# A change to a kernel

A Trainium2 kernel in raw Bass. Each change is traced through the code before it is run; then its result is given, and at the end why.

## The inputs

From the reference program:

~~~python
D_MODEL = 1024
BATCH = 1
SEQ = 512
DEPTH = 2
GRID_W = 64
CTX_LEN = 256
ROPE_BASE = 10000.0
Q_BLOCK = 128
EPS = 1e-6
MLA_HEADS = D_MODEL // 128
MLA_NOPE = 64
MLA_ROPE = 32
MLA_QK = MLA_NOPE + MLA_ROPE
MLA_V = 64
Q_LORA = 3 * D_MODEL // 8
KV_LORA = D_MODEL // 4
MLA_IN = Q_LORA + KV_LORA + MLA_ROPE
CONV_CH = D_MODEL // 2
CONV_K = 31
EVEN_IN = MLA_IN + 2 * CONV_CH
EVEN_OUT = MLA_HEADS * MLA_V + CONV_CH
RW_N = 64
RW_HEADS = D_MODEL // 128
RW_DIM = RW_HEADS * RW_N
DECAY_LORA = 64
ICLR_LORA = 64
GATE_LORA = 128
SHIFT_K = 3
RW_IN = 3 * RW_DIM + 2 * DECAY_LORA + 2 * ICLR_LORA + GATE_LORA
GN_EPS = 64e-5
NA_HEADS = D_MODEL // 128
NA_DIM = 64
WIN_H = 8
WIN_W = 16
NA_IN = 3 * NA_HEADS * NA_DIM
ODD_IN = RW_IN + NA_IN
ODD_OUT = RW_DIM + NA_HEADS * NA_DIM
N_EXPERTS = 16
D_EXPERT = D_MODEL
EC_FACTOR = 2
N_HEADS = 16
HEAD_DIM = D_MODEL // N_HEADS
HD = N_HEADS * HEAD_DIM
ROT_DIM = HEAD_DIM // 4
ROPE_THETA = 500000.0
N_KV_GROUPS = 2
CMP_LEN = 32
def setup_inputs(seed=0):
    out = dict(first_inputs(seed))
    for name, value in second_inputs(seed + 1).items():
        if name != "x":
            out[name + "_2"] = value
    return out
def setup_inputs(seed=0):
    import zlib
    import numpy as np
    out = dict(_drawn_inputs(seed))
    spreads = {}
    factors = {'norm1_g': 3.21,
     'mla_q_norm': 8.0,
     'mla_kv_norm': 7.194,
     'mla_q_g': 8.0,
     'mla_k_g': 8.0,
     'cv_dw_b': 5.405,
     'cv_ln_g': 4.174,
     'cv_ln_b': 8.0,
     'rw_w2': 4.635,
     'rw_k_k': 4.117,
     'rw_k_a': 3.308,
     'rw_r_k': 2.944,
     'rw_gn_g': 5.622,
     'rw_gn_b': 8.0,
     'na_q_g': 8.0,
     'na_k_g': 8.0,
     'na_rpb': 6.93,
     'a_norm_2': 4.938,
     'a_b_f_2': 2.942,
     'a_q_gain_2': 8.0,
     'a_k_gain_2': 7.623,
     'kv_norm_2': 8.0,
     'kc_pe_2': 8.0,
     'vc_pe_2': 63.198,
     'kc_gain_2': 8.0,
     'ks_gain_2': 8.0,
     'kw_gain_2': 8.0,
     'b_norm_2': 8.0,
     'b_b_gate_2': 49.39,
     'b_q_gain_2': 8.0,
     'f_norm_2': 2.744,
     'f_conv_b_2': 5.716}
    for name, (base, spread) in spreads.items():
        noise = np.random.default_rng([zlib.crc32(name.encode()), seed]).standard_normal(out[name].shape)
        drawn = base * np.exp(spread * noise) if base else spread * noise
        out[name] = __import__('jax').numpy.asarray(drawn.astype(out[name].dtype))
    for name, factor in factors.items():
        out[name] = (out[name] * factor).astype(out[name].dtype)
    return out
~~~

## The kernel

This version passes the check below. Parts that the changes do not touch are left out, as marked.

~~~python
from collections import namedtuple
from contextlib import ExitStack
import concourse.bass as bass
import numpy as np
from concourse import mybir
F32 = mybir.dt.float32
F32R = mybir.dt.float32r
I32 = mybir.dt.int32
ALU = mybir.AluOpType
ACT = mybir.ActivationFunctionType
AX_X = mybir.AxisListType.X
P = 128
D = 1024
# ... lines 14 to 18 left out
NT = LT + CT
TOK = SEQ + CTX
# ... lines 21 to 75 left out
def modulation(nc, cT, padded, select4, ada_w, ada_b, modT, ident, first=(), rest=()):
    W, HK, NL, G = 512, 2, 8, 32
    NCH, STEPS = 2, KD // HK
    PER = D // W
    pieces = [(n, g) for n in range(NCH) for g in range(STEPS)]
    wv = ada_w.rearrange("(g k p) n -> g p k n", p=P, k=HK)
    with Stage(nc) as st:
# ... lines 83 to 101 left out
        turned = st.sem("mod_turned")
# ... lines 103 to 128 left out
        def _(pe):
# ... lines 130 to 144 left out
            for c, (n, g) in enumerate(pieces):
# ... lines 146 to 148 left out
                for k in range(HK):
                    for half in range(PER):
                        c0 = (PER * k + half) * G
# ... lines 152 to 189 left out
class Ahead:
    NAMES = ["landed0", "landed1", "landed2", "landed3", "bias_landed", "used", "sums_kept", "summed", "kept", "stored"]
    def __init__(self, nc, ctx, mods, groups, before, sums=None, per=4):
        self.nc, self.before, self.mods, self.per = nc, before, mods, per
# ... lines 194 to 199 left out
        self.b, self.rows = mods["b"], mods["rows"]
# ... lines 201 to 210 left out
    def load(self, eng, s):
        c, g = s // 4, s % 4
        layer, c0 = self.where[c]
# ... lines 214 to 219 left out
        for i, (layer, c0) in enumerate(self.groups):
# ... lines 221 to 227 left out
    def partial(self, pe, c, ps):
# ... lines 229 to 233 left out
        for g in range(4):
            pe.wait_ge(self.landed[g], 16 * (done + 1))
            for k in range(2):
                c0 = 32 * (g % 2 * 2 + k)
# ... lines 238 to 250 left out
    def keep_partial(self, act, c, ps):
# ... lines 252 to 255 left out
        self.nc.scalar.activation(self.part, ps[c % 2][:, :], ACT.Copy).then_inc(self.sums_kept, 1)
    def keep_total(self, act, c, ps):
        act.wait_ge(self.summed, self.before + c + 1)
        self.nc.scalar.activation(self.sums[self.slot(c), c % 4, :], ps[2 + c % 2][0:2, :], ACT.Copy).then_inc(self.kept, 1)
# ... lines 260 to 271 left out
    def store(self, sp, chunks):
        a, n = chunks[0], len(chunks)
        layer, c0 = self.where[a]
# ... lines 275 to 298 left out
        turned = st.sem("turned")
# ... lines 300 to 403 left out
def linear(nc, h, K, w, jobs, RING=3, whole=None, low_from=None, beside=(), mod=None, then=None, early=None, residual=None):
# ... lines 405 to 414 left out
    before = [sum(len(units(p)) for p in pieces[:c]) for c in range(len(pieces) + 1)]
    with Stage(nc) as st:
# ... lines 417 to 449 left out
        def _(pe):
            u = 0
            for c, piece in enumerate(pieces):
                job, a, b = piece
                pe.wait_ge(split, c + 1)
                for unit in units(piece):
                    if u >= NB:
                        pe.wait_ge(kept, u - NB + 1)
                    if job[0] == "tok":
# ... lines 459 to 462 left out
                        cols = slice(t * P, (t + 1) * P)
                    else:
                        f, (r0, r1) = unit
                        out = ps[u % NB][:, 0:r1 - r0]
                        cols = slice(r0, r1)
# ... lines 468 to 496 left out
        def _(dve):
# ... lines 498 to 505 left out
            for i, t in enumerate(whole_tiles):
                cols = slice(t * P, (t + 1) * P)
# ... lines 508 to 529 left out
def normed_linear(nc, x, segments, h, w, jobs, ident, heads=(), RING=3, beside=(), early=None, arrived=None, guest=None):
    hh, hl = h
    PW, NB, HK, HD = 256, 4, KD // 2, 64
# ... lines 533 to 546 left out
    before = [sum(len(units(p)) for p in pieces[:c]) for c in range(len(pieces) + 1)]
    with Stage(nc) as st:
# ... lines 549 to 554 left out
        wide = [P, max([z[1] for z in shapes], default=1), max([z[2] for z in shapes], default=1)]
# ... lines 556 to 565 left out
        normed, turned = st.sem("normed"), st.sem("turned")
# ... lines 567 to 605 left out
        def _(pe):
# ... lines 607 to 619 left out
            for c, piece in enumerate(pieces):
                job, a, b = piece
                pe.wait_ge(split, c + 1)
                for unit in units(piece):
                    if u >= NB:
                        pe.wait_ge(kept, u - NB + 1)
                    if job[0] == "tok":
# ... lines 627 to 630 left out
                        cols = slice(t * P, (t + 1) * P)
                    else:
# ... lines 633 to 635 left out
                        cols = slice(r0, r1)
# ... lines 637 to 651 left out
        def _(act):
# ... lines 653 to 670 left out
            def rows_hi_part(i):
                t = tiles[i]
                gain, shift = column[t]
                cols = slice(t * P, (t + 1) * P)
                for half in range(2):
                    ks = slice(half * HK, (half + 1) * HK)
                    if shift is not None:
                        act.wait_ge(moved, 2 * i + half + 1)
                        nc.scalar.activation(hh[:, ks, cols], part[:, half], ACT.Copy).then_inc(rows_hi, 1)
# ... lines 680 to 719 left out
        def _(dve):
# ... lines 721 to 735 left out
            def shifted_lo(j):
                ks, cols = slice(j % 2 * HK, (j % 2 + 1) * HK), slice(tiles[j // 2] * P, (tiles[j // 2] + 1) * P)
                dve.wait_ge(rows_hi, j + 1)
                tt(hl[:, ks, cols], part[:, j % 2], hh[:, ks, cols].bitcast(F32), ALU.subtract).then_inc(rows_split, 1)
            def rows_lo_part(i):
                t = tiles[i]
                gain, shift = column[t]
                cols = slice(t * P, (t + 1) * P)
# ... lines 744 to 791 left out
            def head_rope(c):
                if c in roped:
# ... lines 794 to 796 left out
                    for y in range(2):
                        ws, other = slice(y * 8, y * 8 + 8), slice(8 - y * 8, 16 - y * 8)
# ... lines 799 to 849 left out
def product_norm(nc, parts, w, x, early, bufs, gain, nT, ffn, side):
    (oh, ol), (hh, hl) = parts, nT
    wh, wl, xn, row = bufs
    HK, NL, NC = KD // 2, 2, 4
    wv = w.rearrange("(g k p) n -> g p k n", p=P, k=HK)
    chunks = [(c0, g) for c0 in (0, 512) for g in range(2)]
    with Stage(nc) as st:
# ... lines 857 to 862 left out
        summed, kept = st.sem("rows_summed"), st.sem("rows_kept")
        squared, total, root_ready = st.sem("squared"), st.sem("squares_added"), st.sem("root_ready")
        eps_ready, row_landed = st.sem("eps_ready"), st.sem("gain_landed")
        normed, turned = st.sem("rows_normed"), st.sem("halves_turned")
# ... lines 867 to 870 left out
        def _(sp):
            for c in range(NL, NC):
                c0, g = chunks[c]
                sp.wait_ge(split, HK + c - NL)
                sp.dma_start(land[:, c % NL, :, :], wv[g][:, :, c0:c0 + 512]).then_inc(landed[c % NL], 16)
# ... lines 876 to 915 left out
        def _(act):
# ... lines 917 to 935 left out
            for c in range(NC):
# ... lines 937 to 941 left out
                for k in range(HK if c == 0 else 0):
                    nc.scalar.activation(wh[:, 0, k, :], land[:, 0, k, :], ACT.Copy).then_inc(hi_ready, 1)
                if c:
                    nc.scalar.activation(wh[:, c % NL, :, :], land[:, c % NL, :, :], ACT.Copy).then_inc(hi_ready, 1)
            for t in range(LT):
                square(t, 0)
            for c in range(ffn.AHEAD):
                act.wait_ge(ffn.early.landed[c], 16)
                nc.scalar.activation(ffn.wh[:, c, :], ffn.early.land[:, c, :], ACT.Copy).then_inc(ffn_hi, 1)
# ... lines 951 to 1018 left out
def head_norm(nc, z, tiles, heads, dim, gain, pre=None, rope=None, scale=1.0, mod=None, pieces=()):
    n = len(tiles)
    with Stage(nc) as st:
# ... lines 1022 to 1060 left out
        def _(dve):
# ... lines 1062 to 1079 left out
            if rope:
                rtiles, c0, halves, w, cos, sin = rope
                W = halves * 2 * w
# ... lines 1083 to 1101 left out
def turn(nc, jobs, ident, split=False, rows=None, beside=(), early=None):
    with Stage(nc) as st:
        ps = [st.ps(f"turn_ps{i}", [P, 512]) for i in range(4)]
        turned = st.sem("turned")
# ... lines 1106 to 1110 left out
        def _(sp):
            if early is not None and rows is not None:
                early.load_first(sp)
            if rows is not None:
                sp.wait_ge(*rows)
# ... lines 1116 to 1134 left out
        def _(act):
            for u, (srcs, dst, _) in enumerate(jobs if split else ()):
                act.wait_ge(turned, u + 1)
                m, c = srcs[0].shape[1], sum(s.shape[0] for s in srcs)
                nc.scalar.activation(dst[0], ps[u % 4][0:m, 0:c], ACT.Copy).then_inc(hi_ready, 1)
# ... lines 1140 to 1152 left out
def turn_stacks(nc, jobs, ident, ahead=(), ahead_landed=None):
    with Stage(nc) as st:
# ... lines 1155 to 1157 left out
        turned = st.sem("turned")
# ... lines 1159 to 1184 left out
        def _(act):
            for u, (src, hi, _) in enumerate(jobs):
                act.wait_ge(turned, u + 1)
                nc.scalar.activation(hi, ps[u % 4][:, 0:src.shape[1] * P], ACT.Copy).then_inc(hi_ready, 1)
# ... lines 1189 to 1198 left out
def paired_attention(nc, groups, ident, early=None, spare=None, bias_landed=None, beside=None):
# ... lines 1200 to 1215 left out
    with Stage(nc) as st:
# ... lines 1217 to 1223 left out
        sm = st.sb("prob_sum", [P, SM])
# ... lines 1225 to 1234 left out
        turned = st.sem("probs_turned")
# ... lines 1236 to 1254 left out
        def _(pe):
# ... lines 1256 to 1270 left out
            def values(c):
# ... lines 1272 to 1283 left out
                for j in range(steps):
                    for y in range(2):
                        i = 2 * c + y
                        mm = nc.tensor.matmul(out[64 * y:64 * y + 64, 0:P], units[i][2][j], pT[:, i % ST, j * P:(j + 1) * P],
                                              start=(fresh and not opening and j == 0), stop=(last and j == steps - 1),
                                              skip_group_check=True)
# ... lines 1290 to 1303 left out
        def _(act):
            def copy(i):
                if i >= ST:
                    act.wait_ge(summed, (i - ST) // 2 + 1)
                for k in range(first[i], first[i + 1]):
                    _, a, b = chunks[k]
                    act.wait_ge(turned, k + 1)
                    nc.scalar.activation(pT[:, i % ST, a:b], pt[k % 2][:, 0:b - a], ACT.Copy).then_inc(tkept, 1)
# ... lines 1312 to 1463 left out
def conv_norm(nc, acc, outT, gain, bias, ident, copy, early):
    W = 4 * P
    with Stage(nc) as st:
# ... lines 1467 to 1470 left out
        rows = [st.ps(f"rows_ps{t}", [P, W]) for t in range(NT)]
        cols = [st.ps(f"columns_ps{i}", [P, 4, P]) for i in range(2)]
        moved = st.sem("rows_moved")
        turned = st.sem("rows_turned")
# ... lines 1475 to 1542 left out
class RowGains:
    def __init__(self, nc, ctx, d, i, rows, mod_dram):
        self.nc, self.rows = nc, rows
        self.shared = ctx.enter_context(nc.sbuf_tensor(f"gains_then_rows_{Stage.turn}", [P, 4, D], F32))
# ... lines 1547 to 1556 left out
def mixture(nc, d, i, x, nt, mod_dram, cst, gains, arrived, landed, loaded):
# ... lines 1558 to 1560 left out
    R = LR + CR
    NS = 2 if CR else 1
    rows_of = [0] * LT + [1] * (nt - LT)
    E = N_EXP
    HK, QK = KD // 2, KD // 4
    LW, CW = D // 2, D // 4
    W = LW + (CW if CR else 0)
# ... lines 1568 to 1579 left out
    with Stage(nc) as st:
# ... lines 1581 to 1587 left out
        rows, ys = [shared[0:R, c, :] for c in range(2)], [shared[:, 2 + c, 0:W] for c in range(2)]
# ... lines 1589 to 1610 left out
        py = st.ps("down_ps", [P, D])
# ... lines 1612 to 1637 left out
        before = list(loaded)
# ... lines 1639 to 1701 left out
        def _(pe):
# ... lines 1703 to 1751 left out
            def latent_part(out, v, g):
# ... lines 1753 to 1755 left out
                for kk in range(QK):
                    k = q * QK + kk
                    for n in range(2):
                        mm = nc.tensor.matmul(out[n * 64:(n + 1) * 64, 0:LW], v[:, k, 0:LR],
                                              land[c][:, kk, n * LW:(n + 1) * LW], start=(k == 0), stop=(k == KD - 1),
                                              skip_group_check=True)
                if not CR:
                    mm.then_inc(used, 1)
            def context_part(out, v, g):
                c = g % NL
                q = order[g][2]
                for kk in range(QK):
                    k = q * QK + kk
                    for n in range(4):
                        mm = nc.tensor.matmul(out[n * 32:(n + 1) * 32, LW:W], v[:, k, LR:R],
                                              land[c][:, kk, n * CW:(n + 1) * CW], start=(k == 0), stop=(k == KD - 1),
                                              skip_group_check=True, tile_position=(0, n * 32))
# ... lines 1773 to 1809 left out
        def _(act):
            def rows_kept(e):
                for half in range(2):
                    act.wait_ge(rows_turned, 2 * e + half + 1)
                    nc.scalar.activation(xs[:, half * HK:(half + 1) * HK, :],
                                         misc[half][:, 0:HK * R].rearrange("p (k r) -> p k r", k=HK),
                                         ACT.Copy).then_inc(xs_ready, 1)
# ... lines 1817 to 1828 left out
            def keep_scores(t):
                act.wait_ge(summed, t + 1)
                nc.scalar.activation(left[:, t * P:(t + 1) * P], scores(t), ACT.Copy).then_inc(scores_kept, 1)
# ... lines 1832 to 1834 left out
            for t in range(nt):
                for half in range(2):
                    act.wait_ge(n_turned, 2 * t + half + 1)
                    nc.scalar.activation(nT[:, half * HK:(half + 1) * HK, t * P:(t + 1) * P],
                                         (p3, py)[t % 2][:, half * 512:(half + 1) * 512]
                                         .rearrange("p (k r) -> p k r", k=HK), ACT.Copy).then_inc(n_kept, 1)
# ... lines 1841 to 1856 left out
        def _(dve):
            chain = Chain(dve, chained)
            tt = nc.vector.tensor_tensor
            wide = [P, nt, E]
# ... lines 1861 to 1888 left out
            tt(ex[:, :, :], pl, m[:, :].unsqueeze(2).broadcast_to(wide), ALU.subtract).then_inc(ready, 1)
# ... lines 1890 to 1892 left out
            tt(ex[:, :, :], ex[:, :, :], s[:, :].unsqueeze(2).broadcast_to(wide), ALU.mult).then_inc(soft, 1)
# ... lines 1894 to 1927 left out
QL, KVL, RD, DQ = 384, 256, 32, 96
CONV = 512
def even_layer(nc, d, x, modT, gates, cst, mod_dram, ahead, next_loads):
    ident = cst["ident"]
    seg = lambda g: [(0, LT, g, None), (LT, CT, g, None)]
    with ExitStack() as ctx:
# ... lines 1934 to 1939 left out
        with ExitStack() as c1:
# ... lines 1941 to 1944 left out
            M = QL + KVL + RD
            with ExitStack() as c2:
                A = sb("conv_a", [P, 4, TOK], c2)
                G = sb("conv_gate", [P, 4, TOK], c2)
# ... lines 1949 to 1963 left out
            Z = sb("qk_0", [P, NT, H8, DQ], c1)
# ... lines 1965 to 1990 left out
            turn(nc, turned(qT), ident, rows=(mod.stored, 32),
                 beside=[(gates[:, row, :], mod_dram[row, 2 * D:3 * D].partition_broadcast(P)) for row in range(2)])
            def assemble(chain):
                last = nc.vector.tensor_copy(Z[:, :, :, 0:64].rearrange("p t h d -> p (t h) d"),
                                             V[:, :, :, 0:64].rearrange("p t h d -> p (t h) d"))
                for t in tiles:
                    last = nc.vector.tensor_copy(Z[:, t, :, 64:DQ], U[:, t, QL + KVL:].unsqueeze(1)
                                                 .broadcast_to([P, H8, RD]))
                chain(last)
            head_norm(nc, Z, tiles, H8, DQ, cst["k_g"], pre=assemble, rope=rope, mod=mod, pieces=range(8, 12))
            turn(nc, turned(kT), ident, rows=(mod.stored, 64), beside=next_loads)
            O = Z[:, :, :, :].rearrange("p t h d -> p (t h d)")[:, NT * H8 * DQ - 4 * TOK:].rearrange("p (k t) -> p k t", k=4)
# ... lines 2003 to 2013 left out
            free = [(Z[:, :, :, :].rearrange("p t h d -> p (t h d)"), 0, 3), (U[:, :, :].rearrange("p t m -> p (t m)"), 4 * TOK, 1),
# ... lines 2015 to 2051 left out
RC = P
NCHUNK = TOK // RC
# ... lines 2054 to 2056 left out
def wkv_direction(nc, back, LW, CC, AD, U, kk, V, YT, BS, S, em, etm, mid, spare, spare2, cst):
    ident = cst["ident"]
    order = [t * RC for t in ((5, 4, 3, 2, 1, 0) if back else (4, 5, 0, 1, 2, 3))]
    lat = [c0 < SEQ for c0 in order]
    lats = [sum(lat[:s]) for s in range(NCHUNK + 1)]
    lv = cst["levels"][:, 1 if back else 0]
    lvT = cst["levels"][:, 0 if back else 1]
    eye = cst["levels"][:, 0, LEVELS - 1, :]
    incl = cst["incl"][:, 1 if back else 0]
    strict = cst["strict"][:, 1 if back else 0]
# ... lines 2067 to 2072 stand in the diff
    with Stage(nc) as st:
        def buf(name, shape=(P, 4, P)):
            return st.sb(name, list(shape))
        def spared(i):
            return spare2[:, i // 2, i % 2 * 512:(i % 2 + 1) * 512].rearrange("p (j t) -> p j t", j=4)
        e1, At0, Rt0, Bt = (spare[:, 0:4, i * P:(i + 1) * P] for i in range(4))
        At, Rt = (At0, spared(0)), (Rt0, spared(1))
        Kt, ke = (buf(n) for n in ("K", "k_eff"))
        later = spared(2)
        blocks = (P, 4, B)
        Lm = [[buf(f"L_off{g}{i}", blocks) for i in range(2)] for g in range(2)]
        Bk, Kk = buf("B_rows", (P, 512)), buf("K_rows", (P, 512))
        Lr, Lb, X, Zb, Pm = ([buf(f"{n}{g}", blocks) for g in range(2)] for n in
                             ("L", "L_between", "X_blocks", "XT_blocks", "prod"))
        Z0, MT, QB, QK = ([buf(f"{n}{g}") for g in range(2)] for n in ("XT", "MT", "QBT", "QKT"))
        Z = (Z0, [spared(5 + g) for g in range(2)])
        rhs, sa = buf("rhs", (P, 512)), buf("sa", (P, 512))
        S0 = [buf(f"S_scaled{i}") for i in range(2)]
# ... lines 2091 to 2097 stand in the diff
        sm = {n: st.sem(n) for n in names}
        block = st.block()
        def v4(ps):
            return ps[:, :].rearrange("p (h t) -> p h t", h=4)
        def b4(ps):
            return ps[:, 0:4 * B].rearrange("p (h t) -> p h t", h=4)
        def wide(mask):
            return mask.unsqueeze(1).broadcast_to([P, 4, mask.shape[1]])
        def perk(v):
            return v.unsqueeze(2).broadcast_to(W4)
        def sl(buf_, c0):
            return buf_[:, :, c0:c0 + RC]
        @block.gpsimd
        def _(pool):
            chain = Chain(pool, sm["pool_chained"])
            tt = nc.gpsimd.tensor_tensor
            def masked_rows(s, n):
                i = LC * s + n
                if i >= 2:
                    pool.wait_ge(sm["prod_done"], 2 * (LV * ((i - 2) // LC) + (i - 2) % LC) + 2)
                for g in range(2):
                    if n == 0:
                        pool.wait_ge(sm["lr_kept"], 2 * s + g + 1)
                    tt(Lm[g][i % 2][:, :, :], Lr[g][:, :, :], wide(lv[:, n + 1, :]), ALU.mult).then_inc(sm["loff"], 1)
            def key_rates(s):
# ... lines 2123 to 2127 left out
                chain(tt(Bt[:, :, :], sl(kk, order[s]), sl(AD, order[s]), ALU.mult))
            def scaled(s):
                r = U[:, 0:4, order[s]:order[s] + RC]
                R = Rt[s % 2]
# ... lines 2132 to 2135 left out
                pool.wait_ge(sm["exp1"], s + 1)
                tt(Bt[:, :, :], Bt[:, :, :], e1[:, :, :], ALU.mult)
                if s:
                    if lat[s - 1]:
                        pool.wait_ge(sm["gram_k"], 2 * lats[s])
                    else:
                        pool.wait_ge(sm["gram_m"], 2 * s)
# ... lines 2143 to 2149 left out
            for s in range(NCHUNK):
                for n in range(LC):
                    if n == LC - 1 and s + 1 < NCHUNK:
                        key_rates(s + 1)
                    masked_rows(s, n)
                if s + 1 < NCHUNK:
                    scaled(s + 1)
        @block.scalar
        def _(act):
            def exponentials(s):
                act.wait_ge(sm["e1_ready"], s + 1)
                nc.scalar.activation(Rt[s % 2][:, :, :], e1[:, :, :], ACT.Exp)
                act.wait_ge(sm["e2_ready"], s + 1)
                nc.scalar.activation(e1[:, :, :], e1[:, :, :], ACT.Exp, scale=-1.0).then_inc(sm["exp1"], 1)
                nc.scalar.activation(At[s % 2][:, :, :], At[s % 2][:, :, :], ACT.Exp).then_inc(sm["exp2"], 1)
# ... lines 2165 to 2177 stand in the diff
                    act.wait_ge(sm["final_done"], s)
# ... lines 2179 to 2184 stand in the diff
                if s == NCHUNK:
                    break
                for n in range(LV):
                    rows = slice(0, P) if n < LC else co
                    for g in range(2):
                        act.wait_ge(sm["prod_done"], 2 * LV * s + 2 * n + g + 1)
                        nc.scalar.activation(Pm[g][rows, :, :], b4(bp[g])[rows], ACT.Copy).then_inc(sm["prod_kept"], 1)
                    if n == 0:
                        act.wait_ge(sm["turned"], s + 1)
                        nc.scalar.activation(Bk[:, :], m[0][:, :], ACT.Copy)
                        nc.scalar.activation(Kk[:, :], m[1][:, :], ACT.Copy).then_inc(sm["rows_kept"], 1)
                    if n == 2 and s + 1 < NCHUNK:
                        exponentials(s + 1)
        @block.vector
        def _(dve):
# ... lines 2200 to 2202 left out
            def decay_sums(s):
                c0 = order[s]
                if s:
                    dve.wait_ge(sm["bk_ready"], s)
                tt(e1[:, :, :], sl(CC, c0), perk(mid[:, :, c0 // RC]), ALU.subtract).then_inc(sm["e1_ready"], 1)
                dve.wait_ge(sm["e1_ready"], s + 1)
                tt(At[s % 2][:, :, :], e1[:, :, :], sl(LW, c0), ALU.subtract).then_inc(sm["e2_ready"], 1)
            def effective_keys(s):
                c0 = order[s]
                if s:
                    dve.wait_ge(sm["bk_ready"], s)
                chain(stt(out=ke[:, :, :], in0=sl(AD, c0), scalar=1.0, in1=perk(cst["k_a"]), op0=ALU.subtract,
                          op1=ALU.mult))
                stt(out=ke[:, :, :], in0=ke[:, :, :], scalar=1.0, in1=U[:, 4:8, c0:c0 + RC], op0=ALU.add, op1=ALU.mult) \
                    .then_inc(sm["k_eff_ready"], 1)
            def scaled_queries(s):
                A = At[s % 2]
                dve.wait_ge(sm["exp2"], s + 1)
                stt(out=A[:, :, :], in0=sl(kk, order[s]), scalar=-1.0, in1=A[:, :, :], op0=ALU.mult, op1=ALU.mult) \
                    .then_inc(sm["prep"], 1)
            def inverse_start(s):
# ... lines 2224 to 2231 stand in the diff
                    chain(tt(Zb[g][:, :, :], b4(bz[g]), wide(lvT[:, 0, :]), ALU.mult))
                    tt(Zb[g][:, :, :], Zb[g][:, :, :], wide(eye), ALU.add).then_inc(sm["inv_start"], 1)
            def scaled_state(s):
                c = order[s] // RC
                for p0 in (0, 64):
                    ins = tt(S0[s % 2][p0:p0 + 64, :, p0:p0 + 64], S[p0:p0 + 64, :, :],
                             em[p0:p0 + 64, :, c].unsqueeze(2).broadcast_to([64, 4, 64]), ALU.mult)
                ins.then_inc(sm["s0_ready"], 1)
# ... lines 2240 to 2248 left out
            def output_rows(s):
                c0 = order[s]
                dve.wait_ge(sm["y_done"], lats[s] + 1)
                tt(sl(YT, c0), sl(YT, c0), yp, ALU.add).then_inc(sm["y_read"], 1)
            def masked(to, mask, sem, sem_kept, count):
                for g in range(2):
                    dve.wait_ge(sm[sem], count + g + 1)
                    tt(to[g][:, :, :], v4(m[g]), wide(mask), ALU.mult).then_inc(sm[sem_kept], 1)
            for i in range(2):
                last = nc.vector.memset(S0[i][:, :, :], 0.0)
                for g in range(2):
                    last = nc.vector.memset(Z[i][g][:, :, :], 0.0)
# ... lines 2261 to 2265 left out
            for s in range(NCHUNK):
                ahead = s + 1 < NCHUNK
# ... lines 2268 to 2273 left out
                for n in range(LC):
                    i = 2 * LC * s + 2 * n
                    for g in range(2):
                        dve.wait_ge(sm["xz_done"], i + g + 1)
                        if n:
                            dve.wait_ge(sm["z_kept"], i - 2 + g + 1)
                        else:
                            dve.wait_ge(sm["inv_start"], 2 * s + 2)
                        if n < LC - 1:
# ... lines 2283 to 2289 stand in the diff
                        if ahead:
                            decay_sums(s + 1)
                    if n == 2:
                        masked(MT, strict, "gram_m", "mt_kept", 2 * s)
                        if ahead:
                            effective_keys(s + 1)
                    if n == 3:
                        if lat[s]:
                            masked(QK, incl, "gram_k", "qk_kept", 2 * lats[s])
                        if ahead:
# ... lines 2300 to 2306 stand in the diff
            if lat[NCHUNK - 1]:
                output_rows(NCHUNK - 1)
        @block.tensor
        def _(pe):
            mm = nc.tensor.matmul
            def hd(buf_, h):
                return buf_[64 * (h % 2):64 * (h % 2) + 64, h // 2, :]
            def hv(buf_, h):
                return buf_[:, h * 64:(h + 1) * 64]
            def gram(banks, lhs, rh, sem):
                for h in range(8):
                    q, g = h // 2, h % 2
                    ins = mm(banks[g][:, q * P:(q + 1) * P], hd(lhs, h), hd(rh, h), start=True, stop=True,
                             skip_group_check=True)
                    if q == 3:
# ... lines 2322 to 2335 stand in the diff
                pe.wait_ge(sm["x_kept"], 2 * LC * (s + 1))
                pe.wait_ge(sm["z_full"], 2 * (s + 1))
                for h in range(8):
                    ins = mm(hv(m[0], h), Z[s % 2][h % 2][:, h // 2, :], hv(rhs, h), start=True, stop=True,
                             skip_group_check=True)
                ins.then_inc(sm["sa_done"], 1)
            def output_before(s, half):
                c = order[s] // RC
                for j in (2 * half, 2 * half + 1):
                    to = yp[:, j, :]
                    mm(to, S0[s % 2][:, j, :], Rt[s % 2][:, j, :], start=(j == 0), stop=False, skip_group_check=True)
                    for h in (2 * j, 2 * j + 1):
                        mm(to[64 * (h % 2):64 * (h % 2) + 64, :], hv(V[:, c, :], h), QK[h % 2][:, j, :], start=False,
                           stop=False, skip_group_check=True)
            def output_rest(s):
                for j in range(4):
                    for h in (2 * j, 2 * j + 1):
                        ins = mm(yp[64 * (h % 2):64 * (h % 2) + 64, j, :], hv(sa, h), QB[h % 2][:, j, :],
                                 start=False, stop=True, skip_group_check=True)
                ins.then_inc(sm["y_done"], 1)
            def state(s):
# ... lines 2357 to 2360 left out
                for h in range(8):
                    to = m[0][64 * (h % 2):64 * (h % 2) + 64, h // 2 * 64:(h // 2 + 1) * 64]
                    mm(to, hv(Bk, h), hv(sa, h), start=True, stop=False, skip_group_check=True)
                    ins = mm(to, hv(Kk, h), hv(V[:, c, :], h), start=False, stop=True, skip_group_check=True)
# ... lines 2365 to 2367 left out
            def side(s, n):
                A, R = At[s % 2], Rt[s % 2]
                c = order[s] // RC
                if n == 0:
# ... lines 2372 to 2375 left out
                    for i, b in enumerate((Bt, Kt)):
# ... lines 2377 to 2379 left out
                elif n == 1 and lat[s]:
                    pe.wait_ge(sm["rb_ready"], lats[s + 1])
                    pe.wait_ge(sm["rows_kept"], s + 1)
                    gram(m, Bt, R, "gram_q")
                elif n == 2:
                    pe.wait_ge(sm["rows_kept"], s + 1)
                    if lat[s]:
                        pe.wait_ge(sm["qb_kept"], 2 * lats[s + 1])
                    gram(m, Kt, A, "gram_m")
# ... lines 2389 to 2391 left out
                elif n == LV - 1:
# ... lines 2393 to 2396 left out
                    for j in range(4):
                        mm(m[0][:, j * P:(j + 1) * P], A[:, j, :], S0[s % 2][:, j, :], start=True, stop=False,
                           skip_group_check=True)
                        for h in (2 * j, 2 * j + 1):
                            ins = mm(hv(m[0], h), MT[h % 2][:, j, :], hv(V[:, c, :], h), start=False, stop=True,
                                     skip_group_check=True)
                    ins.then_inc(sm["rhs_done"], 1)
            def between(s):
                pe.wait_ge(sm["prod_kept"], 2 * LV * (s + 1))
                pe.wait_ge(sm["x_kept"], 2 * LC * (s + 1))
                pe.wait_ge(sm["rhs_kept"], s + 1)
                for g in range(2):
                    for q in range(4):
                        ins = mm(m[0][co, (4 * g + q) * B:(4 * g + q + 1) * B], X[g][co, q, :], Pm[g][co, q, :],
                                 start=True, stop=True, skip_group_check=True)
                ins.then_inc(sm["final_done"], 1)
            for s in range(NCHUNK):
                A = At[s % 2]
                pe.wait_ge(sm["prep"], s + 1)
# ... lines 2416 to 2425 stand in the diff
                for n in range(LC):
                    i = 2 * LV * s + 2 * n
                    kept = 2 * LC * s + 2 * n
                    for g in range(2):
                        pe.wait_ge(sm["loff"], kept + g + 1)
                        if n:
                            pe.wait_ge(sm["z_kept"], kept - 2 + g + 1)
# ... lines 2433 to 2440 stand in the diff
                        pe.wait_ge(sm["between_kept"], 2 * s + 2)
                    for g in range(2):
                        pe.wait_ge(sm["prod_kept"], i + g + 1)
                        if n:
# ... lines 2445 to 2455 stand in the diff
                side(s, LV - 1)
                for g in range(2):
                    pe.wait_ge(sm["z_kept"], 2 * LC * s + 2 * LC - 2 + g + 1)
                    for q in range(4):
                        ins = mm(bp[g][co, q * B:(q + 1) * B], Lb[g][ro, q, :], Z[s % 2][g][ro, q, ro], start=True,
                                 stop=True, skip_group_check=True)
                    ins.then_inc(sm["prod_done"], 1)
            between(NCHUNK - 1)
            solve(NCHUNK - 1)
            state(NCHUNK - 1)
def decay_and_rate(nc, dr, T, LW, CC, AD, em, etm, mid, w2, a2, cst, mod):
    back = dr == 1
    p0 = 64 * dr
    with Stage(nc) as st:
        keepm = st.sb("keep", [P, TOK])
        LW2 = st.sb("difference", [P, TOK])
        tot = st.sb("total", [P, 4, NCHUNK])
# ... lines 2473 to 2516 left out
        def _(dve):
# ... lines 2518 to 2522 left out
            for j in range(4):
# ... lines 2524 to 2526 left out
                if back:
                    nc.vector.tensor_copy(tot[:, j, :], by(CC)[:, j, :, RC - 1])
                    chain(nc.vector.tensor_tensor(LW2[:, :], LW[:, j, :], CC[:, j, :], ALU.subtract))
                    last = nc.vector.tensor_tensor(by(CC)[:, j], LW2[:, :].rearrange("p (c t) -> p c t", t=RC),
                                                   tot[:, j, :].unsqueeze(2).broadcast_to([P, NCHUNK, RC]), ALU.add)
# ... lines 2532 to 2536 left out
def head_unit_keys(nc, U, kk, T, cst, mod, loads):
    with Stage(nc) as st:
# ... lines 2539 to 2560 left out
        def _(dve):
            chain = Chain(dve, chained)
            wide = [P, 4, TOK]
# ... lines 2564 to 2599 left out
def group_norm_gate(nc, YT, BS, VT, v_kept, T, g2, cst, catT, g2_dram, loads, landed, early):
    with Stage(nc) as st:
# ... lines 2602 to 2646 left out
        def _(act):
            for j in range(4):
                nc.scalar.activation(inv[:, j, :], BS[:, j, :], ACT.Copy, scale=cst["r_k"][:, j:j + 1]).then_inc(rated, 1)
# ... lines 2650 to 2682 left out
def odd_layer(nc, d, x, modT, gates, cst, mod_dram, ahead, arrived):
# ... lines 2684 to 2686 left out
    with ExitStack() as outer, ExitStack() as ctx:
# ... lines 2688 to 2697 left out
        x_kept = nc.dram_tensor("x_kept", (P, LT, D), F32).ap()
# ... lines 2699 to 2738 left out
        S = sb("state", [P, 4, 64])
# ... lines 2740 to 2887 left out
def conv_ffn(nc, d, layer, x, cst, product, side=None, out=None):
# ... lines 2889 to 2893 left out
    with ExitStack() as ctx:
# ... lines 2895 to 2910 left out
        parts, w_out, out_early, bufs = product
# ... lines 2912 to 2929 left out
        rows = (2, 3, 0, 1)
        @block.sync
        def _(sp):
# ... lines 2933 to 2936 left out
            if out is not None:
# ... lines 2938 to 2940 left out
                sp.wait_ge(row_stored, 16 * len(rows))
        @block.tensor
        def _(pe):
            for c in range(UP):
# ... lines 2945 to 2948 left out
                for k in range(KD):
                    cols = slice(k * P, (k + 1) * P)
# ... lines 2951 to 2972 left out
        def _(act):
            def hi_part(c):
# ... lines 2975 to 2977 left out
                nc.scalar.activation(wh[:, c % NP, :], land[:, c % NL, :], ACT.Copy).then_inc(hi_ready, 1)
            for c in range(CHUNKS):
# ... lines 2980 to 2985 left out
                elif 0 < c <= UP:
                    act.wait_ge(prod, j + 1)
                    nc.scalar.activation(gh[:, j, :], cg[1][j % 2][:, :], ACT.Copy).then_inc(hid_hi, 1)
# ... lines 2989 to 3036 left out
class Positions:
# ... lines 3038 to 3061 left out
    def angles(self, dve, chain):
# ... lines 3063 to 3068 left out
        wide = [P, LT + 1, 16]
        A, M, B = self.a[:, :, :], self.m[:, :, :], self.b[:, :, :]
# ... lines 3071 to 3082 left out
        ts(A, A, lim, -lim, ALU.min, ALU.max).then_inc(self.ready, 1)
# ... lines 3084 to 3092 left out
class Compress:
    after = 1
# ... lines 3095 to 3099 left out
    def enter(self, st, tp, roped):
# ... lines 3101 to 3108 left out
        banks = [b[:, :, :].rearrange("p k t -> p (k t)") for b in tp]
# ... lines 3110 to 3149 left out
    def tensor(self, pe):
        mm, turn = self.nc.tensor.matmul, self.nc.tensor.transpose
# ... lines 3152 to 3182 left out
        ins.then_inc(self.rows, 1)
        for i in range(2, 6):
            stack(i)
    def scalar(self, act):
        def hi(i):
# ... lines 3188 to 3190 left out
            self.nc.scalar.activation(to, self.stack[i % 2][:, 0:n], ACT.Copy).then_inc(self.shi, 1)
# ... lines 3192 to 3199 left out
    def vector(self, dve, chain):
        v, z, ss = self.nc.vector, self.zc[:, 0], self.ss[:, :]
        wide = [P, 2, 64]
# ... lines 3203 to 3215 left out
        dve.wait_ge(self.rows, 1)
# ... lines 3217 to 3227 left out
        for y in range(2):
            ws, other = slice(y * 8, y * 8 + 8), slice(8 - y * 8, 16 - y * 8)
# ... lines 3230 to 3235 left out
def compressed_attention(nc, qs, kch, kcl, ET, mask, gate, cst):
# ... lines 3237 to 3239 left out
    with Stage(nc) as st:
        ST = st.sb("scoresT", [P, 4, SEQ])
        E = st.sb("scores", [P, LT, H16, 32])
# ... lines 3243 to 3245 left out
        sm = st.sb("sum", [P, LT, H16])
# ... lines 3247 to 3257 left out
        turned = st.sem("turned")
# ... lines 3259 to 3286 left out
        def _(act):
            for q in (0, 2):
                act.wait_ge(scored, q + 1)
                nc.scalar.activation(ST[:, q, :], ps[q][:, :], ACT.Copy).then_inc(even_kept, 1)
            for i, t in enumerate(tiles):
# ... lines 3292 to 3294 left out
                if i:
                    act.wait_ge(turned, i)
                    nc.scalar.activation(ET[:, tiles[i - 1]].rearrange("p q n -> p (q n)"), ps[(i - 1) % 2][:, :],
                                         ACT.Copy).then_inc(tkept, 1)
# ... lines 3299 to 3305 left out
        def _(dve):
            chain = Chain(dve, chained)
            tt = nc.vector.tensor_tensor
            def subtracted(i):
                t = tiles[i]
                e, m = E[:, t, :, 0:blocks[t]], mx[:, t, :]
                wide = [P, H16, blocks[t]]
# ... lines 3313 to 3315 left out
                tt(e, e, m.unsqueeze(2).broadcast_to(wide), ALU.subtract).then_inc(sub, 1)
            def normalised(i):
                t = tiles[i]
                e, z = E[:, t, :, 0:blocks[t]], sm[:, t, :]
                wide = [P, H16, blocks[t]]
# ... lines 3321 to 3329 left out
                tt(e, e, z.unsqueeze(2).broadcast_to(wide), ALU.mult).then_inc(probs, 1)
# ... lines 3331 to 3344 left out
        turned = st.sem("gates_turned")
# ... lines 3346 to 3443 left out
def build(nc, d, out):
    with ExitStack() as ctx:
# ... lines 3446 to 3451 left out
        wide = ["q_g", "k_g", "na_q_g", "na_k_g", "a_q_gain", "a_k_gain", "b_q_gain", "kc_gain", "ks_gain",
# ... lines 3453 to 3473 left out
        def ahead(c, groups, before, sums=None, per=4):
# ... lines 3475 to 3491 left out
def host_inputs(a):
# ... lines 3493 to 3526 left out
    before = (i[:, None] < i[None, :]).astype(np.float32)
# ... lines 3528 to 3530 left out
    lv = np.stack([(b[:, None] // (2 * s) == b[None, :] // (2 * s)) & (b[:, None] // s > b[None, :] // s)
# ... lines 3532 to 3573 left out
~~~

## The check

Each version is built for the chip and then run in the instruction-level simulator with its race detector on. The run must end, and the outputs must be finite and agree with the reference within bounds. A version can fail by a data race, a semaphore race, a deadlock, NaN or inf, wrong values, a read of memory that it has not written, or a refusal by the build. The simulator fills memory that was never written with NaN and refuses most reads of bytes that still belong to an earlier tile.

## Change 1, to the kernel above

~~~diff
--- before.py
+++ after.py
@@ -2067,6 +2067,7 @@
     W4 = [P, 4, P]
     B = RC // 2
     half = [slice(0, B), slice(B, RC)]
+    other = (half[1], half[0])
     ro, co = (half[0], half[1]) if back else (half[1], half[0])
     LV = LEVELS - 1
     LC = LV - 1
@@ -2091,7 +2092,7 @@
         bp, bx, bz = ([st.ps(f"{n}{g}", [P, 512]) for g in range(2)] for n in ("prod_ps", "x_ps", "z_ps"))
         m = [st.ps(f"side_ps{g}", [P, 512]) for g in range(2)]
         yp = m[1][:, :].rearrange("p (j t) -> p j t", j=4)
-        names = ["e1_ready", "e2_ready", "exp1", "exp2", "prep", "turned", "rows_kept", "gram_x", "gram_z", "gram_m",
+        names = ["e1_ready", "e2_ready", "exp1", "exp2", "prep", "turned", "rows_kept", "gram_x", "gram_l", "gram_z", "gram_m",
                  "gram_q", "gram_k", "lr_kept", "between_kept", "final_done", "z_full", "inv_start", "mt_kept", "qb_kept", "qk_kept", "loff", "prod_done",
                  "prod_kept", "xz_done", "x_kept", "z_kept", "s0_ready", "rhs_done", "rhs_kept", "sa_done", "sa_kept",
                  "y_done", "y_read", "state_done", "state_read", "chained", "k_eff_ready", "bk_ready", "rb_ready", "pool_chained"]
@@ -2165,13 +2166,8 @@
             exponentials(0)
             for s in range(NCHUNK + 1):
                 if s < NCHUNK:
-                    if s:
-                        act.wait_ge(sm["loff"], 2 * LC * s)
-                        act.wait_ge(sm["inv_start"], 2 * s)
                     for g in range(2):
                         act.wait_ge(sm["gram_x"], 2 * s + g + 1)
-                        nc.scalar.activation(Lr[g][:, :, :], b4(bx[g]), ACT.Copy).then_inc(sm["lr_kept"], 1)
-                    for g in range(2):
                         nc.scalar.activation(Lb[g][ro, :, :], bx[g][ro, 4 * B:8 * B].rearrange("p (h t) -> p h t", h=4),
                                              ACT.Copy).then_inc(sm["between_kept"], 1)
                 if s:
@@ -2179,6 +2175,12 @@
                     for g in range(2):
                         nc.scalar.activation(Z[(s - 1) % 2][g][co, :, ro], m[0][co, g * 4 * B:(g + 1) * 4 * B]
                                              .rearrange("p (h t) -> p h t", h=4), ACT.Copy).then_inc(sm["z_full"], 1)
+                if s < NCHUNK:
+                    if s:
+                        act.wait_ge(sm["loff"], 2 * LC * s)
+                    for g in range(2):
+                        act.wait_ge(sm["gram_l"], 2 * s + g + 1)
+                        nc.scalar.activation(Lr[g][:, :, :], b4(bp[g]), ACT.Copy).then_inc(sm["lr_kept"], 1)
                 if s:
                     act.wait_ge(sm["sa_done"], s)
                     nc.scalar.activation(sa[:, :], m[0][:, :], ACT.Copy).then_inc(sm["sa_kept"], 1)
@@ -2224,8 +2226,8 @@
                 if s:
                     dve.wait_ge(sm["final_done"], s)
                 for g in range(2):
-                    dve.wait_ge(sm["lr_kept"], 2 * s + g + 1)
-                    chain(tt(X[g][:, :, :], Lr[g][:, :, :], wide(lv[:, 0, :]), ALU.mult))
+                    dve.wait_ge(sm["gram_x"], 2 * s + g + 1)
+                    chain(tt(X[g][:, :, :], b4(bx[g]), wide(lv[:, 0, :]), ALU.mult))
                     tt(X[g][:, :, :], X[g][:, :, :], wide(eye), ALU.add)
                 for g in range(2):
                     dve.wait_ge(sm["gram_z"], 2 * s + g + 1)
@@ -2283,7 +2285,7 @@
                             tt(Zb[g][:, :, :], Zb[g][:, :, :], b4(bz[g]), ALU.add).then_inc(sm["z_kept"], 1)
                             tt(X[g][:, :, :], X[g][:, :, :], b4(bx[g]), ALU.add).then_inc(sm["x_kept"], 1)
                         else:
-                            tt(Z[s % 2][g][ro, :, ro], Zb[g][ro, :, :], b4(bz[g])[ro], ALU.add).then_inc(sm["z_kept"], 1)
+                            tt(Z[s % 2][g][ro, :, ro], Zb[g][co, :, :], b4(bz[g])[co], ALU.add).then_inc(sm["z_kept"], 1)
                     if n == 1:
                         if lat[s]:
                             masked(QB, incl, "gram_q", "qb_kept", 2 * lats[s])
@@ -2300,7 +2302,7 @@
                             scaled_queries(s + 1)
                 for g in range(2):
                     tt(X[g][co, :, :], X[g][co, :, :], b4(bx[g])[co], ALU.add)
-                    tt(Z[s % 2][g][co, :, co], Zb[g][co, :, :], b4(bz[g])[co], ALU.add).then_inc(sm["x_kept"], 1)
+                    tt(Z[s % 2][g][co, :, co], Zb[g][ro, :, :], b4(bz[g])[ro], ALU.add).then_inc(sm["x_kept"], 1)
                 dve.wait_ge(sm["rhs_done"], s + 1)
                 nc.vector.tensor_copy(rhs[:, :], m[0][:, :]).then_inc(sm["rhs_kept"], 1)
             new_state(NCHUNK - 1)
@@ -2322,14 +2324,15 @@
                         ins.then_inc(sm[sem], 1)
             def gram_blocks(banks, lhs, rh, parts, sem):
                 for q in range(4):
-                    for i, (rows, cols, c0) in enumerate(parts):
+                    for i, (to, rows, cols, c0) in enumerate(parts):
                         for g in range(2):
                             h = 2 * q + g
-                            ins = mm(banks[g][rows, c0 + q * B:c0 + (q + 1) * B], hd(lhs, h)[:, rows], hd(rh, h)[:, cols],
+                            ins = mm(banks[g][to, c0 + q * B:c0 + (q + 1) * B], hd(lhs, h)[:, rows], hd(rh, h)[:, cols],
                                      start=True, stop=True, skip_group_check=True)
                             if q == 3 and i == len(parts) - 1:
                                 ins.then_inc(sm[sem], 1)
-            diagonal = [(half[0], half[0], 0), (half[1], half[1], 0)]
+            diagonal = [(hb, hb, hb, 0) for hb in half]
+            swapped = [(o, hb, hb, 0) for hb, o in zip(half, other)]
             def solve(s):
                 if lat[s]:
                     output_before(s, 0)
@@ -2416,10 +2419,11 @@
                 pe.wait_ge(sm["bk_ready"], s + 1)
                 if s:
                     pe.wait_ge(sm["x_kept"], 2 * LC * s)
-                gram_blocks(bx, A, Bt, diagonal + [(ro, co, 4 * B)], "gram_x")
+                gram_blocks(bx, A, Bt, diagonal + [(ro, ro, co, 4 * B)], "gram_x")
                 if s:
                     between(s - 1)
-                gram_blocks(bz, Bt, A, diagonal, "gram_z")
+                gram_blocks(bp, A, Bt, swapped, "gram_l")
+                gram_blocks(bz, Bt, A, swapped, "gram_z")
                 if s:
                     solve(s - 1)
                     state(s - 1)
@@ -2433,8 +2437,8 @@
                         else:
                             pe.wait_ge(sm["inv_start"], 2 * s + g + 1)
                         for q in range(4):
-                            for hb in half:
-                                ins = mm(bp[g][hb, q * B:(q + 1) * B], Lm[g][(LC * s + n) % 2][hb, q, :], Zb[g][hb, q, :],
+                            for hb, o in zip(half, other):
+                                ins = mm(bp[g][hb, q * B:(q + 1) * B], Lm[g][(LC * s + n) % 2][o, q, :], Zb[g][o, q, :],
                                          start=True, stop=True, skip_group_check=True)
                         ins.then_inc(sm["prod_done"], 1)
                     if n == 0:
@@ -2445,11 +2449,11 @@
                             pe.wait_ge(sm["x_kept"], kept - 2 + g + 1)
                         for q in range(4):
                             cols = slice(q * B, (q + 1) * B)
-                            for hb in half if n < LC - 1 else [co]:
-                                mm(bx[g][hb, cols], Pm[g][hb, q, :], X[g][hb, q, :], start=True, stop=True,
-                                   skip_group_check=True)
-                            for hb in half:
-                                ins = mm(bz[g][hb, cols], X[g][hb, q, :], Pm[g][hb, q, :], start=True, stop=True,
+                            for hb, o in zip(half, other):
+                                if n < LC - 1 or hb == co:
+                                    mm(bx[g][hb, cols], Pm[g][hb, q, :], X[g][hb, q, :], start=True, stop=True,
+                                       skip_group_check=True)
+                                ins = mm(bz[g][o, cols], X[g][hb, q, :], Pm[g][hb, q, :], start=True, stop=True,
                                          skip_group_check=True)
                         ins.then_inc(sm["xz_done"], 1)
                     side(s, n)
~~~

### Trace

1. Hunks in order.
   - `other` is added: the two 64-row halves, exchanged (B = 64).
   - Semaphore `gram_l` is added.
   - ScalarE: the `inv_start` wait is dropped. The `Lb` copy from `bx` follows `gram_x` directly. The `Lr` copy moves after `z_full` and reads `b4(bp[g])` after `gram_l`.
   - VectorE `inverse_start`: `X` comes from `b4(bx[g])` after `gram_x`, not from SBUF `Lr`.
   - VectorE: the two final `Z` writes read `Zb` and `bz` from the opposite half.
   - TensorE: `gram_blocks` gains an output half `to`. `swapped` is defined. `gram_l` goes into `bp`, and `gram_z` into `bz` swapped.
   - The product reads `Lm` and `Zb` at `o` and writes `bp` at `hb`. The `bz` update writes at `o`.

2. Are the swapped values still right? With hb = 0:64, `gram_l` puts the block of rows 0:64 in `bp[g][64:128]`, so `Lr[64:128]` and `Lm[64:128]` hold it. `gram_z` puts the matching transpose block in `bz[g][64:128]`, hence in `Zb[64:128]`. The product uses `Lm[g][..][o, q, :], Zb[g][o, q, :]` and writes `bp[g][hb`, so `Pm[0:64]` is in its natural place. `X` stays natural, and `bx[g][hb` comes from `Pm[hb]` and `X[hb]`. `bz[g][o, cols]` comes from `X[hb]`, `Pm[hb]`, landing beside the right `Zb`. The masks `lv`, `lvT` and `eye` are 64 columns wide, and the level masks in `lv` and `lvT` are built from `b // s` comparisons. They serve both halves alike if they repeat per half; the line forming `b` is left out. `eye` already serves both halves as an identity. No wrong value shows here.

3. Does the finish undo the swap? `Z[ro,:,ro]` takes `Zb[co]` and `bz[co]`, where the block of `ro` lives. `Z[co,:,co]` takes `[ro]`. On the last trip `if n < LC - 1 or hb == co` keeps only the `co` update of `bx`, matching the closing add on `X[g][co]`. Slice equality is by value, so the test holds for either direction. The last instruction of each q is a `bz` matmul with o = half[0], so `ins` is always bound before `xz_done`.

4. Operand legality. Each product matmul has both SBUF operands at `o`, with output start 0 or 64, which is a valid row and column tile position. The final VectorE add has one SBUF and one PSUM input in the same half and its output in the other. The Trainium skill's page on VectorE tracks input and output start quadrants separately in its held rule and requires only two SBUF inputs to share a quadrant. Here there is just one SBUF input, so the hang clause does not apply.

5. Row tiles writing one bank. In `bp[g]` the upper output half always comes from the lower rows and vice versa. The closing product, `Lb[g][ro` into `bp[g][co`, has the same pairing. In `bz[g]` the pairing is also fixed. `gram_l` writes both halves of `bp[g]` from row tile g, but product n = 0 waits `loff`, which follows `lr_kept`, so the two do not overlap.

6. Is `bp` free for `gram_l`? At s = 0 nothing used it. At s = 1, `between(0)` first waits `prod_kept >= 2 * LV`, so every ScalarE copy of `bp` for s = 0 is done. Later trips scale the same way. On the reader's side, pool's `masked_rows(s, 0)` waits `lr_kept` 2s+g+1 before incrementing `loff`, and TensorE waits `loff` at kept+g+1 before overwriting `bp[g]`.

7. Does dropping the `inv_start` wait expose `Lr` or `Lb`? VectorE no longer reads `Lr`. Pool's reads are covered by `loff >= 2 * LC * s`. `Lb` of s-1 is read by the closing product, and ScalarE waited on that product's `prod_done` in its n = LV-1 trip. Both rewrites are ordered.

8. Deadlock? For s = 1, TensorE runs `gram_x`, `between(0)` (`final_done` = 1), `gram_l`, `gram_z`, `solve(0)`. ScalarE runs `Lb`, `final_done`, `z_full`, then `loff` and `gram_l`. `solve(0)` needs `z_full` = 2, which is issued before ScalarE waits for `gram_l`. `loff` needs only pool's work of s = 0. `sa_done` comes after `Lr`. At s = NCHUNK the new block is guarded. There is no cycle in the printed lines.

9. Who reads `bx` after `gram_x`, and in what order? ScalarE:
   `act.wait_ge(sm["gram_x"], 2 * s + g + 1)` then `Lb[g][ro, :, :], bx[g][ro, 4 * B:8 * B]`.
   VectorE: `dve.wait_ge(sm["gram_x"], 2 * s + g + 1)` then `X[g][:, :, :], b4(bx[g])`, columns 0:256.
   `bx` is `[P, 512]` in fp32, or 2 KiB: one bank. Columns 0:256 and 256:512 share it, and rows `ro` are two quadrants that both readers touch.

10. Does anything order those two reads? At s = 0 both start on `gram_x` = 1 for bank 0 and 2 for bank 1; `if s:` skips the `final_done` wait. At s = 1 VectorE also waits `final_done` 1. That needs `prod_kept`, raised by ScalarE before its `Lb` copy, and it does not need `between_kept`. ScalarE's copy waits on nothing from `inverse_start`. The last trip is the same. The only use of `between_kept` is TensorE's wait before the first `bx` update, which protects the later overwrite and not this pair. Lines before `inverse_start`'s call are left out, but its own waits are fully printed.

11. Did the earlier text have this pair? There ScalarE read both parts of `bx` in turn, and VectorE read `Lr` in SBUF after `lr_kept`. Its first read of `bx` came after `xz_done`, behind `between_kept`. The edit removes that separation. The Trainium skill's PSUM page says any two of the three engines on one bank and quadrant at once raise a collision, with a ScalarE read against a VectorE read and disjoint columns included, and that the readers mostly get wrong data.

12. The overwrite of `bx` by the first update is safe: product n = 0 waits `inv_start`, raised after both `X` reads, and the update waits `between_kept` 2s+2.

13. Weighing. Values, counts, legality and progress hold on the printed lines. The one fault is the unordered pair of reads of one `bx` bank, released by the same increment at s = 0 and again on every chunk. It is a bank conflict rather than a value dependence, so a pass remains possible if the detector ignores two reads. The forecast is a data race by PSUM bank conflict.

Verdict before the run: it fails with a data race (chance of passing: 41 in 100).

### Result

The version failed with a data race.

~~~text
PsumBankConflict: PSUM bank conflict (core 0): Activation READ(x_ps0_27) and the earlier DVE READ(x_ps0_27) both use PSUM bank 2, partitions 64-95, and nothing orders them: the earlier instruction is DVE instruction #1289 and engine Activation is only synchronized with DVE instructions through #1286.
Prior Instruction I-15340 : DVE TensorTensor wait:S[gram_x_27]>=1 out=[dt.float32@X_blocks0_27_set:[[256, 128], [1, 256]]] in=[dt.float32@x_ps0_27_set:[[512, 128], [1, 256]], dt.float32@levels_set:[[896, 128], [0, 4], [1, 64]]] op=AluOpType.mult  update:S[chained_27]++1
Current Instruction I-15051 : ACT Activation wait:S[gram_x_27]>=1 out=[dt.float32@L_between0_27_set+16384:[[256, 64], [1, 256]]] in=[dt.float32@x_ps0_27_set+33024:[[512, 64], [1, 256]], 0, 1, 0] func=ActivationFunctionType.Copy  update:S[between_kept_27]++1
~~~

## Trying a fix

Steps 9 to 11 found it: DVE TensorTensor #1289 and the Activation copy into `L_between0` both wait for `gram_x_27` >= 1 and read bank 2, `x_ps0_27`, with ordering only through #1286. The `X` read must follow the `Lb` copy, per bank.

~~~diff
--- before.py
+++ after.py
@@ -2228,4 +2228,5 @@
                 for g in range(2):
                     dve.wait_ge(sm["gram_x"], 2 * s + g + 1)
+                    dve.wait_ge(sm["between_kept"], 2 * s + g + 1)
                     chain(tt(X[g][:, :, :], b4(bx[g]), wide(lv[:, 0, :]), ALU.mult))
                     tt(X[g][:, :, :], X[g][:, :, :], wide(eye), ALU.add)
~~~

ScalarE raises `between_kept` once per bank, so 2s+g+1 puts its copy of `bx[g]` before VectorE's read. That copy waits on `gram_x`, not on `inverse_start`; TensorE raises `gram_x` before `between(s - 1)`, so no cycle appears. `inv_start` and the existing `between_kept` wait still protect the overwrite. The remaining risk is a hidden fault in the swapped halves or the `bp` reuse, where masks and some calls are left out; passing is likely. Chance of passing: 86 in 100.

The patched version passed the check.

The pass confirms that the added `between_kept` wait orders the two reads in the simulator; the patched version was not run on a chip. It cures the fault and keeps the whole change. VectorE gives up reading `bx[g]` before ScalarE's copy of that bank, and its `gram_x` wait becomes redundant, since the copy already waits for `gram_x`. The rule asks for an order, not for this one: making ScalarE wait for VectorE's read instead would also order the pair. That was not tried, and whether it leaves no cycle depends on left-out VectorE lines.

## Why change 1 failed

The deciding rule is on the Trainium skill's PSUM page: two engines on one bank and quadrant need an order, reads included. A chip would be harmed if the reads overlap; that was not run. Before the change, ScalarE read both parts of `bx` in turn, `inverse_start` read SBUF `Lr` after `lr_kept`, and VectorE touched `bx` only after `xz_done`, behind TensorE's wait on `between_kept`.

The trace in hindsight. The forecast was right; steps 9 to 11 decided it. Step 5 has false words: "the upper output half always comes from the lower rows" and, for `bz[g]`, "the pairing is also fixed". `gram_blocks` feeds both output halves from row tile g, as step 5 itself then says of `gram_l`. Its conclusion stands: `loff` separates `gram_l` from the product, and for `bz` the update waits `prod_kept`, which follows `inv_start` and hence `gram_z`. The failing run settles step 13's doubt: the detector counts two reads. Step 2 rested on the left-out line forming `b`; the patched version, which keeps the swap, supports it in the simulator.

To carry over. When an edit adds an access to a PSUM bank or moves one to another engine or place in the order, check that any two engines' accesses to the same bank and quadrant are ordered, even when both are reads of disjoint columns released by one semaphore.
